# A change to a kernel

A Trainium2 kernel in raw Bass. Each change is traced through the code before it is run; then its result is given, and at the end why.

## The inputs

From the reference program:

~~~python
D_MODEL = 1024
BATCH = 1
SEQ = 256
DEPTH = 2
N_MIXERS = 2
EPS = 1e-6
A_HEADS = 16
A_KV_HEADS = 4
A_HEAD_DIM = D_MODEL // A_HEADS
A_GROUP = A_HEADS // A_KV_HEADS
A_QKV_DIM = (A_HEADS + 2 * A_KV_HEADS) * A_HEAD_DIM
WINDOW = 128
ROPE_THETA = 10000.0
B_HEADS = 8
B_HEAD_DIM = D_MODEL // B_HEADS
B_KEY_DIM = B_HEADS * B_HEAD_DIM
B_IN_DIM = 4 * B_KEY_DIM + 2 * B_HEADS
CONV_WIDTH = 4
CHUNK = 64
D_FF = 3584
N_EXPERTS = 8
TOP_K = 2
kernel_name = "hybrid_swa_sink_gdn_moe"
_drawn_inputs = setup_inputs
def setup_inputs(seed: int = 0) -> dict:
    key = jax.random.key(seed)
    ks = iter(jax.random.split(key, 32))
    n_a = (DEPTH + 1) // 2
    n_b = DEPTH // 2
    def normal(shape, scale):
        return jax.random.normal(next(ks), shape, jnp.float32) * scale
    def gain(shape):
        return 1.0 + 0.02 * jax.random.normal(next(ks), shape, jnp.float32)
    x = jax.random.normal(next(ks), (BATCH, SEQ, D_MODEL), jnp.float32)
    dt = jnp.exp(jax.random.uniform(next(ks), (n_b, B_HEADS), jnp.float32, math.log(1e-3), math.log(1e-1)))
    dt_bias = dt + jnp.log(-jnp.expm1(-dt))
    a_log = jnp.log(jax.random.uniform(next(ks), (n_b, B_HEADS), jnp.float32, 1.0, 16.0))
    return {
        'x': x,
        'a_norm': gain((n_a, D_MODEL)),
        'a_w_qkv': normal((n_a, D_MODEL, A_QKV_DIM), D_MODEL ** -0.5),
        'a_b_qkv': normal((n_a, A_QKV_DIM), 0.02),
        'a_sinks': normal((n_a, A_HEADS), 1.0),
        'a_w_o': normal((n_a, A_HEADS * A_HEAD_DIM, D_MODEL), (A_HEADS * A_HEAD_DIM) ** -0.5),
        'f_norm': gain((n_a, D_MODEL)),
        'f_w_gate': normal((n_a, D_MODEL, D_FF), D_MODEL ** -0.5),
        'f_w_up': normal((n_a, D_MODEL, D_FF), D_MODEL ** -0.5),
        'f_w_down': normal((n_a, D_FF, D_MODEL), D_FF ** -0.5),
        'b_norm': gain((n_b, D_MODEL)),
        'b_w_in': normal((n_b, D_MODEL, B_IN_DIM), D_MODEL ** -0.5),
        'b_conv_w': normal((n_b, CONV_WIDTH, 3 * B_KEY_DIM), CONV_WIDTH ** -0.5),
        'b_a_log': a_log,
        'b_dt_bias': dt_bias,
        'b_o_norm': gain((n_b, B_HEAD_DIM)),
        'b_w_o': normal((n_b, B_KEY_DIM, D_MODEL), B_KEY_DIM ** -0.5),
        'm_norm': gain((n_b, D_MODEL)),
        'm_w_router': normal((n_b, D_MODEL, N_EXPERTS), D_MODEL ** -0.5),
        'm_w_gate': normal((n_b, N_EXPERTS, D_MODEL, D_FF), D_MODEL ** -0.5),
        'm_w_up': normal((n_b, N_EXPERTS, D_MODEL, D_FF), D_MODEL ** -0.5),
        'm_w_down': normal((n_b, N_EXPERTS, D_FF, D_MODEL), D_FF ** -0.5),
        'final_norm': gain((D_MODEL,)),
    }
def setup_inputs(seed=0):
    import zlib
    import numpy as np
    out = dict(_drawn_inputs(seed))
    spreads = {}
    factors = {}
    for name, (base, spread) in spreads.items():
        noise = np.random.default_rng([zlib.crc32(name.encode()), seed]).standard_normal(out[name].shape)
        drawn = base * np.exp(spread * noise) if base else spread * noise
        out[name] = __import__('jax').numpy.asarray(drawn.astype(out[name].dtype))
    for name, factor in factors.items():
        out[name] = (out[name] * factor).astype(out[name].dtype)
    return out
~~~

## The kernel

This version passes the check below. Parts that the changes do not touch are left out, as marked.

~~~python
import concourse.bass as bass
from concourse import mybir
from contextlib import ExitStack
import numpy as np
D = 1024
T = 256
TT = T // 128
KD = D // 128
F = 3584
CH = 512
NC = F // CH
E = 8
# ... lines 13 to 22 left out
RAW = 6
SPLIT = 3
SUB = 2048
# ... lines 26 to 35 left out
def per_partition_columns(a_norm, f_norm, b_norm, m_norm, conv_w, w_in, w_router):
    gains = [np.asarray(g, np.float32)[0].reshape(KD, 128).T for g in (a_norm, f_norm, b_norm, m_norm)]
    taps = np.asarray(conv_w, np.float32)[0].reshape(TAPS * 24, 128).T
    wide = np.concatenate([np.asarray(w_in, np.float32)[0][:, 4096:4112], np.asarray(w_router, np.float32)[0]], 1)
# ... lines 40 to 63 left out
def hybrid_kernel(nc, x, a_w_qkv, a_b_qkv, a_sinks, a_w_o, f_w_gate, f_w_up, f_w_down,
# ... lines 65 to 74 left out
    with ExitStack() as ctx:
# ... lines 76 to 78 left out
        def sem(name):
            if name not in sems:
                sems[name] = ctx.enter_context(nc.semaphore(name))
            return sems[name]
        sb("pad_weights", [128, 224])
        WH = sb("w_high", [128, SPLIT, SUB], f32r)
        WL = sb("w_low", [128, SPLIT, SUB], f32r)
        W = sb("w_raw", [128, RAW, SUB])
# ... lines 87 to 98 left out
        cols = col_w[:, 0:128]
# ... lines 100 to 126 left out
        with ExitStack() as c:
            cv = sb("cv", [128, 24, T], c=c)
            with ExitStack() as c2:
                WL4 = sb("w_o_low", [128, SUB], f32r, c=c2)
# ... lines 131 to 138 left out
            with ExitStack() as c2:
                WH4 = sb("w_o_high", [128, SUB], f32r, c=c2)
# ... lines 141 to 145 left out
            (ba_b, ba_a, t_a, t_b, beta, gate, gcum, egc, kdec, egn, sso, rso) = (
                sb(n, HS, c=c) for n in ("ba_b", "ba_a", "t_a", "t_b", "beta", "gate", "gcum", "egc",
                                         "kdec", "egn", "sso", "rso"))
# ... lines 149 to 200 left out
        GDN_COLS = (2, 3, 0, 1, 4, 5, 6, 7)
        def halves(s):
            return slice(HALF * s, HALF * s + HALF)
# ... lines 204 to 211 left out
        w_in = [sem(f"w_in{i}") for i in range(RAW)]
        hi_done, lo_done = sem("hi_done"), sem("lo_done")
# ... lines 214 to 234 left out
        def raw_view(slot, kind):
            if kind == "cols":
                return W[:, slot, :].rearrange("p (k c) -> p k c", k=4)
            return W[:, slot, :].rearrange("p (f c) -> p f c", f=2)
        def fetch(sp, n, r, kind, src):
# ... lines 240 to 245 stand in the diff
                act.wait_ge(w_used, n - SPLIT + 1 + r * RAW)
            nc.scalar.activation(WH[:, n % SPLIT, :], W[:, n % RAW, :], ACT.Copy).then_inc(hi_done, 1)
        def split_low(dve, n, r=0):
            dve.wait_ge(hi_done, n + 1 + r * RAW)
            nc.vector.tensor_tensor(WL[:, n % SPLIT, :], W[:, n % RAW, :], WH[:, n % SPLIT, :].bitcast(f32),
                                    ALU.subtract).then_inc(lo_done, 1)
        def high_low(n, blocks):
            w = "p (k c) -> p k c"
            return (WH[:, n % SPLIT, :].rearrange(w, k=blocks), WL[:, n % SPLIT, :].rearrange(w, k=blocks))
# ... lines 255 to 258 left out
        def col_src(w, cb, half):
            return w.rearrange("(k p) c -> p k c", p=128)[:, 4 * half:4 * half + 4, cb * CH:(cb + 1) * CH]
        block = ctx.enter_context(nc.Block())
        @block.sync
        def _(sp):
            def fetch_cols(n, w, blocks):
                for cb in range(blocks):
                    for half in range(2):
                        fetch(sp, n, 0, "cols", col_src(w, cb, half))
                        n += 1
            def ffn_stream(n0, r0, gate, up, down, loop_r):
# ... lines 270 to 276 left out
                for i, (w, half) in enumerate(((g, 0), (g, 1), (u, 0), (u, 1))):
                    fetch(sp, n0 + i, r0, "cols", block_of(w, half, 0))
                with sp.Fori(0, NC - 1) as i:
                    r = loop_r(i)
                    for k, (w, half) in enumerate(((g, 0), (g, 1), (u, 0), (u, 1))):
                        fetch(sp, n0 + 4 + k, r, "cols", block_of(w, half, i + 1))
                    for half in range(2):
                        fetch(sp, n0 + 8 + half, r, "rows", d[:, ds(4 * i + 2 * half, 2), :])
                for half in range(2):
                    fetch(sp, n0 + SUBS_FFN - 2 + half, r0, "rows", d[:, 4 * (NC - 1) + 2 * half:4 * (NC - 1) + 2 * half + 2, :])
            x_v = x[0].rearrange("(t p) d -> p t d", p=128)
            for t in range(TT):
                sp.dma_start(h[:, t], x_v[:, t]).then_inc(sem(f"x_in{t}"), 16)
            sp.dma_start(cst[:, 0:128], consts[:, 0:128]).then_inc(sem("ident_in"), 16)
# ... lines 291 to 296 stand in the diff
                for half in range(2):
                    for cb in range(2):
                        fetch(sp, base["att"] + 6 + 2 * half + cb, 0, "cols", col_src(a_w_o[0], cb, half))
            if "ffn" in stages:
                ffn_stream(base["ffn"], 0, f_w_gate, f_w_up, f_w_down, lambda i: i)
            if "gdn" in stages:
                for c, cb in enumerate(GDN_COLS):
                    for half in range(2):
                        fetch(sp, base["gdn"] + 2 * c + half, 0, "cols", col_src(b_w_in[0], cb, half))
                fetch_cols(base["gdn"] + 16, b_w_o[0], D // CH)
            if "moe" in stages:
                n0 = base["moe"]
                def fetch_block(n, r, m):
                    if n >= RAW:
                        sp.wait_ge(lo_done, n - RAW + 1 + r * RAW)
                    sp.dma_start(W[:, n % RAW, :], m_w_blocks[m] if isinstance(m, int) else m_w_blocks[ds(m, 1)].rearrange("a p c -> p (a c)"))\
                        .then_inc(w_in[n % RAW], 16)
                def job(j, e):
                    for k in range(4):
                        fetch_block(n0 + k, j * NC, e * SUBS_FFN + k)
                    with sp.Fori(0, NC - 1) as i:
# ... lines 318 to 323 left out
                with sp.Fori(0, E * NC - 1) as q:
# ... lines 325 to 328 left out
                sp.wait_ge(sem("jobs_done"), 1)
                njobs = sp.value_load(jobs[0:1, NJ:NJ + 1], min_val=E, max_val=JOBS)
                with sp.Fori(E, JOBS) as j:
                    with sp.If(j < njobs):
                        e = sp.value_load(jobs[0:1, ds(j + 1, 1)], min_val=0, max_val=E - 1)
                        job(j, e)
            out_v = out[0].rearrange("(t p) d -> p t d", p=128)
            for t in range(TT):
                sp.wait_ge(sem("fin_done"), t + 1)
                sp.dma_start(out_v[:, t], fin[:, t]).then_inc(sem("stored"), 16)
            sp.wait_ge(sem("stored"), 16 * TT)
        @block.gpsimd
        def _(pool):
# ... lines 342 to 347 left out
            def norm(name):
                n = norm_no[name]
                for t in range(TT):
                    s = slice(t, t + 1)
# ... lines 352 to 360 left out
            def list_jobs():
# ... lines 362 to 369 left out
                link(G.tensor_tensor(offs[:], opos[:], iota8, ALU.subtract))
# ... lines 371 to 421 left out
            def deltanet_pool():
# ... lines 423 to 427 left out
                for t in range(TT):
                    G.tensor_tensor(E_[:, t], over_heads(C("mask_t"), BH), per_head(gcum[:, t], 128), ALU.subtract)\
# ... lines 430 to 463 left out
                for l in range(2, LEVELS):
# ... lines 465 to 472 left out
                    if l == 4:
                        G.tensor_tensor(k_tok[:, 0], k_tok[:, 0], per_head(kdec[:, 0], BD), ALU.mult).then_inc(sem("kd_done"), 1)
# ... lines 475 to 484 left out
            for st in ("att", "ffn", "gdn", "moe"):
                if st not in stages:
                    continue
                norm(st)
                if st == "att":
                    pool.wait_ge(w_in[1], 16)
                    pool.dma_start(bias[:], a_b_qkv[0].partition_broadcast(128)).then_inc(loaded_att, 16)
                    pool.dma_start(sinks[:], a_sinks[0].partition_broadcast(128)).then_inc(loaded_att, 16)
                    pool.wait_ge(lo_done, base["att"] + 4)
# ... lines 494 to 498 left out
                if st != "gdn":
                    continue
# ... lines 501 to 503 left out
        def _(act):
# ... lines 505 to 512 left out
            def small_high():
                act.wait_ge(sem("cols_in"), 16)
                nc.scalar.activation(sw[:, :, 0], small_w, ACT.Copy).then_inc(sem("swH_done"), 1)
# ... lines 516 to 523 left out
            def turn(name, scaled):
# ... lines 525 to 527 left out
                for b in range(4):
                    act.wait_ge(xt_ps, 4 * m + b + 1)
                    for kk in range(2):
                        k = 2 * b + kk
                        scale = cols[:, 8 * NORM_COL[name] + k:8 * NORM_COL[name] + k + 1] if scaled else 1.0
                        last = nc.scalar.activation(xH[:, k, :], PS[:, 4 + b, 256 * kk:256 * kk + 256], ACT.Copy, scale=scale)
# ... lines 534 to 538 left out
            def turn_tile(name, t):
                b0, m = TILE_BANK[name, t], TILE_NO[name, t]
                for b in range(2):
                    act.wait_ge(sem("tile_ps"), 2 * m + b + 1)
                    nc.scalar.activation(xH[:, 4 * b:4 * b + 4, 128 * t:128 * t + 128],
                                         PS[:, b0 + b, :].rearrange("p (k c) -> p k c", k=4), ACT.Copy).then_inc(sem("tile_high"), 1)
            def attention(n0):
                f0 = base["ffn"]
                def evict_qk(i, t, bank):
                    act.wait_ge(sem("qkT_ps"), 2 * i + t + 1)
                    b = (8, 0, 4)[i]
                    nc.scalar.activation(qkT[:, b:b + 4, 128 * t:128 * t + 128], PS[:, bank, :].rearrange("p (b c) -> p b c", b=4),
                                         ACT.Copy, scale=1.0 if i == 0 else AD ** -0.5).then_inc(sem("qkT_done"), 1)
                def exps(a):
# ... lines 553 to 556 left out
                    for hh in range(AG):
                        last = nc.scalar.activation(prob[:, a % 2, hh, 0:nk], PS[:, 2 + 2 * (a % 2) + hh % 2, hh // 2 * nk:hh // 2 * nk + nk],
                                                    ACT.Exp, bias=negm[:, a, hh:hh + 1])
                    last.then_inc(sem("exp_done"), 1)
                def sink_exp(a):
                    act.wait_ge(sem("sink_in"), a + 1)
                    nc.scalar.activation(sink_e[:, a], sink_e[:, a], ACT.Exp).then_inc(sem("sink_exp"), 1)
                def probs_out(a):
# ... lines 565 to 567 left out
                        act.wait_ge(sem("pv_ps"), a - 1)
                    nc.scalar.activation(probT[:, a % 2, 0:AG * (t + 1), :],
                                         PS[:, 6:7 + t, :].rearrange("p b (n q) -> p (b n) q", q=128), ACT.Copy)\
                        .then_inc(sem("probT_done"), 1)
                def o_high(half, t):
                    act.wait_ge(sem("tile_ps"), 2 * half + t + 1)
# ... lines 574 to 585 stand in the diff
                for n in range(3, 6):
                    split_high(act, n0 + n)
                evict_qk(0, 0, 4)
                evict_qk(0, 1, 5)
                split_high(act, n0 + 6)
# ... lines 591 to 633 left out
            def ffn(n0):
# ... lines 635 to 638 left out
                def turned(c):
                    for t in range(TT):
                        act.wait_ge(sem("f_turn_ps"), 2 * c + t + 1)
                        nc.scalar.activation(faH[:, t], PS[:, 6 + t, :].rearrange("p (f q) -> p f q", f=4), ACT.Copy)\
# ... lines 643 to 656 left out
            def deltanet(n0):
# ... lines 658 to 668 left out
                def first_tap(c):
                    act.wait_ge(w_used, n0 + 2 * c + 2)
                    cb = GDN_COLS[c]
                    for f in range(4):
                        w = 32 + 24 * (TAPS - 1) + 4 * cb + f
                        last = nc.scalar.activation(cv[:, 4 * cb + f, :], PS[:, 2 * (c % 2) + f // 2, T * (f % 2):T * (f % 2) + T],
                                                    ACT.Copy, scale=cols[:, w:w + 1])
                    last.then_inc(sem("tap0_done"), 1)
                def silu(c):
                    act.wait_ge(sem("taps_done"), c + 1)
                    cb = GDN_COLS[c]
                    nc.scalar.activation(cv[:, 4 * cb:4 * cb + 4, :], cv[:, 4 * cb:4 * cb + 4, :], ACT.Silu)\
# ... lines 681 to 690 left out
                def turned_back(j):
                    dst = (kT, qT)[j // 2][:, 4 * (j % 2):4 * (j % 2) + 4, :]
                    act.wait_ge(sem("tT_ps"), j + 1)
                    nc.scalar.activation(dst, PS[:, A:A + 2, :].rearrange("p b (n q) -> p (b n) q", q=T), ACT.Copy)\
                        .then_inc(sem("tT_done"), 1)
                def decay_exp(t):
                    act.wait_ge(sem("decay_in"), t + 1)
                    nc.scalar.activation(E_[:, t], E_[:, t], ACT.Exp).then_inc(sem("decay_done"), 1)
# ... lines 699 to 702 left out
                act.wait_ge(sem("gate_in"), 1)
                link(nc.scalar.activation(t_a[:], t_a[:], ACT.Exp))
                nc.scalar.activation(t_a[:], t_a[:], ACT.Ln, bias=1.0)
                nc.scalar.activation(beta[:], ba_b[:], ACT.Exp, scale=-1.0)
                nc.scalar.activation(nega[:], hpar[:, 0], ACT.Exp).then_inc(sem("gate_exp"), 1)
# ... lines 708 to 714 stand in the diff
                squares(0)
                split_high(act, n0 + 7)
                silu(1)
# ... lines 718 to 724 stand in the diff
                silu(2)
                split_high(act, n0 + 10)
                first_tap(3)
                decay_exp(1)
                squares(2)
# ... lines 730 to 741 left out
                def v_evict(c):
# ... lines 743 to 745 left out
                    nc.scalar.activation(v_tok[:, :, h0:h0 + 4, :], PS[:, b:b + 2, :].rearrange("p t (n d) -> p t n d", d=BD), ACT.Copy)\
# ... lines 747 to 757 left out
                def left(l, t):
                    n = 2 * (l - 1) + t
                    act.wait_ge(sem("yn_ps"), n + 1)
                    nc.scalar.activation(Y[0:HALF, t], half_bank((CC, B)[t], 0), ACT.Copy).then_inc(sem("y_left"), 1)
                def new_x(l, t):
# ... lines 763 to 765 left out
                        act.wait_ge(sem("xf_zero"), 1)
                    for s in range(2):
                        dst = X[halves(s), t] if l < LEVELS - 1 else XF[halves(s), t, :, halves(s)]
                        last = nc.scalar.activation(dst, half_bank(A, s), ACT.Copy)
                    last.then_inc(sem("x_done"), 1)
                for l in range(1, LEVELS):
# ... lines 772 to 782 stand in the diff
                for t in range(TT):
                    act.wait_ge(sem("x12_ps"), t + 1)
                    nc.scalar.activation(XF[0:HALF, t, :, HALF:128], PS[0:HALF, (CC, B)[t] + 1, :].rearrange("p (n q) -> p n q", q=HALF),
                                         ACT.Copy).then_inc(sem("x12_done"), 1)
                for k, (dst, b) in enumerate(((x0_s, Z), (s1_s, A), (x1_s, A))):
                    act.wait_ge(sem("scan_ps"), 2 * k + 1)
                    nc.scalar.activation(dst[:, 0:4, :], pair(b)[:, 0:4, :], ACT.Copy).then_inc(sem("scan_left"), 1)
                    if k == 0:
                        act.wait_ge(w_in[(n0 + 19) % RAW], 16 * ((n0 + 19) // RAW + 1))
                        nc.scalar.activation(WH4[:], W[:, (n0 + 19) % RAW, :], ACT.Copy).then_inc(hi_done, 1)
# ... lines 793 to 803 left out
            def experts(n0):
                act.dma_start(w_fin[:], bcast(final_norm)).then_inc(sem("w_fin_in"), 16)
                def rows_high(t):
                    act.wait_ge(xs_done, TT * norm_no["moe"] + t + 1)
                    nc.scalar.activation(xsH[:, t], xs[:, t], ACT.Copy).then_inc(sem("xsH_done"), 1)
                def all_gate_high(t):
# ... lines 810 to 813 left out
                    nc.scalar.activation(ysH[:, CH * t:CH * t + CH], PS[:, 2 + t, :], ACT.Copy).then_inc(sem("all_gate_high"), 1)
# ... lines 815 to 826 left out
                for b in range(2):
                    act.wait_ge(sem("gathered_ps"), b + 1)
                    nc.scalar.activation(xH[:, 4 * b:4 * b + 4, 0:128], PS[:, 6 + b, :].rearrange("p (k c) -> p k c", k=4), ACT.Copy)\
# ... lines 830 to 833 left out
                nc.scalar.activation(w1[:], gap[:], ACT.Exp).then_inc(sem("gap_exp"), 1)
                def turned_in(j):
                    act.wait_ge(sem("gather_ps"), j + 1)
                    for b in range(2):
                        last = nc.scalar.activation(xH[:, 4 * b:4 * b + 4, 0:128], PS[:, 5 + b, :].rearrange("p (k c) -> p k c", k=4), ACT.Copy)
# ... lines 839 to 842 left out
                def turned(q):
                    act.wait_ge(sem("m_turn_ps"), q + 1)
                    nc.scalar.activation(maH[:], PS[:, 4, :].rearrange("p (f q) -> p f q", f=4), ACT.Copy)\
                        .then_inc(sem("m_high_done"), 1)
                def y_out(j):
                    act.wait_ge(w_used, n0 + 4 + (j + 1) * NC * RAW)
                    act.wait_ge(sem("y_stored"), 16 * Y_CLEAR + 16 * j)
                    nc.scalar.activation(ys[:].rearrange("p (b n) -> p b n", b=2), PS[:, 2:4, :], ACT.Copy).then_inc(sem("ys_out"), 1)
                def y_high(n, r):
                    act.wait_ge(w_used, n + r * RAW)
                    nc.scalar.activation(ysH[:].rearrange("p (b n) -> p b n", b=2), PS[:, 2:4, :], ACT.Copy)\
# ... lines 854 to 900 left out
                ffn(base["ffn"])
            if "gdn" in stages:
                deltanet(base["gdn"])
            if "moe" in stages:
                experts(base["moe"])
# ... lines 906 to 912 stand in the diff
                for b in range(4):
                    for kk in range(2):
                        for t in range(TT):
                            k = 2 * b + kk
                            last = nc.tensor.transpose(PS[:, 4 + b, 256 * kk + 128 * t:256 * kk + 128 * t + 128],
                                                       src[:, t, 128 * k:128 * k + 128], ident)
# ... lines 919 to 921 left out
            def tokens_by_columns(name, n, bank, cb):
                for half in range(2):
                    pe.wait_ge(lo_done, n + half + 1)
                    wh, wl = high_low(n + half, 4)
                    for t in range(TT):
                        for kk in range(4):
                            k = 4 * half + kk
                            if cb == 0 and t == 0:
# ... lines 930 to 933 left out
            def small_projection(o, t, which):
                width = which.stop - which.start
                for k in range(KD):
                    c = slice(128 * t, 128 * t + 128)
# ... lines 938 to 940 left out
            def turn_tile(name, src, t, ready, value):
                b0 = TILE_BANK[name, t]
                pe.wait_ge(ready, value)
                for b in range(2):
                    for kk in range(4):
                        k = 4 * b + kk
                        last = nc.tensor.transpose(PS[:, b0 + b, 128 * kk:128 * kk + 128], src[:, t, 128 * k:128 * k + 128], ident)
                    last.then_inc(sem("tile_ps"), 1)
            def attention(n0):
# ... lines 950 to 959 stand in the diff
                                   wh[:, kk], wl[:, kk], k == 0, k == KD - 1)
                    if t == 1:
                        last.then_inc(w_used, 1)
                    elif half == 1:
                        last.then_inc(sem("piece_ps"), 1)
# ... lines 965 to 970 left out
                def scores(a):
# ... lines 972 to 980 left out
                    for hh in range(AG):
                        hd = AG * g + hh
                        r = slice(64 * (hd % 2), 64 * (hd % 2) + 64)
# ... lines 984 to 1017 left out
                def out_piece(half, t, cb, bank):
                    n = n0 + 6 + 2 * half + cb
                    pe.wait_ge(lo_done, n + 1)
# ... lines 1021 to 1089 left out
            def ffn(n0):
                def first_gate(half, t):
                    pe.wait_ge(lo_done, n0 + half + 1)
                    pe.wait_ge(sem("tile_low"), 2 * TILE_NO["ffn", t] + half + 1)
                    wh, wl = high_low(n0 + half, 4)
                    for kk in range(4):
                        k = 4 * half + kk
                        last = mm3(PS[:, t, :], xH[:, k, 128 * t:128 * t + 128], xL[:, k, 128 * t:128 * t + 128],
                                   wh[:, kk], wl[:, kk], k == 0, k == KD - 1)
                    if t:
                        last.then_inc(w_used, 1)
# ... lines 1101 to 1108 stand in the diff
                    for half in range(2):
                        pe.wait_ge(lo_done, n + half + 1 + r * RAW)
                        if half == 0 and free is not None:
                            pe.wait_ge(free, value)
                        wh, wl = high_low(n + half, 4)
# ... lines 1114 to 1126 left out
                def down(n, r, c):
                    for half in range(2):
                        pe.wait_ge(lo_done, n + half + 1 + r * RAW)
# ... lines 1130 to 1147 left out
            def deltanet(n0):
                A, B, CC, Z = 4, 6, 2, 0
                turn("gdn", xs, xs_done, 2 * (norm_no["gdn"] + 1))
                def conv(c, half):
                    n = n0 + 2 * c + half
                    pe.wait_ge(lo_done, n + 1)
# ... lines 1154 to 1156 left out
                    for f in range(4):
                        for kk in range(4):
# ... lines 1159 to 1161 left out
                            col = slice(128 * f, 128 * f + 128)
# ... lines 1163 to 1165 left out
                def tokens(c):
                    cb = GDN_COLS[c]
# ... lines 1168 to 1175 left out
                    for t in range(TT):
                        for hh in range(4):
                            last = nc.tensor.transpose(PS[:, b + t, 128 * hh:128 * hh + 128],
                                                       cv[:, 4 * cb + hh, 128 * t:128 * t + 128], ident)
                        last.then_inc(sem("tok_ps"), 1)
                def turn_back(j):
                    src = (k_tok, q_tok)[j // 2]
                    pe.wait_ge(sem("tok_done"), 2 * j + 2)
                    for hh in range(4):
                        for t in range(TT):
                            col = T * (hh % 2) + 128 * t
                            last = nc.tensor.transpose(PS[:, A + hh // 2, col:col + 128], src[:, t, 4 * (j % 2) + hh, :], ident)
# ... lines 1188 to 1195 left out
                def key_key(t):
                    c = slice(128 * t, 128 * t + 128)
                    heads(A, lambda o, hh: nc.tensor.matmul(o, kT[:, hh, c], kT[:, hh, c], start=True, stop=True)).then_inc(sem("kk_ps"), 1)
                def key_query(t, b):
                    c = slice(128 * t, 128 * t + 128)
                    heads(b, lambda o, hh: nc.tensor.matmul(o, kT[:, hh, c], qT[:, hh, c], start=True, stop=True)).then_inc(sem("kq_ps"), 1)
                def gate_piece(c, half, t, k0, k1):
                    n = n0 + 12 + 2 * c + half
                    pe.wait_ge(lo_done, n + 1)
# ... lines 1205 to 1208 left out
                                   wh[:, kk], wl[:, kk], k == 0, k == KD - 1)
                    if t == TT - 1 and k1 == 4:
                        last.then_inc(w_used, 1)
                conv(0, 0)
                conv(0, 1)
# ... lines 1214 to 1227 stand in the diff
                pe.wait_ge(sem("gcum_done"), 1)
                gate_rows(0, B)
                conv(2, 1)
                tokens(1)
                pe.wait_ge(sem("tok_done"), 2)
# ... lines 1233 to 1374 left out
                def project(t, i, bank):
# ... lines 1376 to 1379 left out
                    if t == 0:
                        pe.wait_ge(lo_done, n0 + 17 + i)
# ... lines 1382 to 1401 left out
            def logits(t):
                pe.wait_ge(sem("swL_done"), 1)
                pe.wait_ge(sem("tile_low"), 2 * TILE_NO["moe", t] + 2)
                small_projection(PS[:, 4 + t, 0:2 * E], t, slice(16, 16 + E)).then_inc(sem("logit_ps"), 1)
            def experts(n0):
                def all_gate(t, half):
                    pe.wait_ge(lo_done, n0 + half + 1)
# ... lines 1409 to 1416 left out
                def gather(t):
                    pe.wait_ge(sem("xsL_done"), t + 1)
                    pe.wait_ge(sem("pick0_done"), t + 1)
                    for k in range(KD):
                        o = PS[:, 6 + k // 4, 128 * (k % 4):128 * (k % 4) + 128]
                        c = slice(128 * k, 128 * k + 128)
# ... lines 1423 to 1428 left out
                nc.tensor.matmul(PS[:, 4, 64:64 + E], C("before"), sel[:, 0], start=True, stop=True).then_inc(sem("place_ps"), 1)
# ... lines 1430 to 1436 left out
                nc.tensor.matmul(PS[:, 5, 64:64 + E], C("before"), sel[:, 1], start=False, stop=True)
# ... lines 1438 to 1441 left out
                for t in range(TT):
                    pe.wait_ge(sem("all_gate_low"), t + 1)
                    cols_t = slice(CH * t, CH * t + CH)
# ... lines 1445 to 1448 left out
                def gate_up(n, r, bank):
                    for half in range(2):
                        pe.wait_ge(lo_done, n + half + 1 + r * RAW)
# ... lines 1452 to 1462 left out
                def down(n, r, first, last_chunk):
                    for half in range(2):
                        pe.wait_ge(lo_done, n + half + 1 + r * RAW)
# ... lines 1466 to 1555 left out
        def _(dve):
# ... lines 1557 to 1562 left out
            def small_low():
                dve.wait_ge(sem("swH_done"), 1)
                V.tensor_tensor(sw[:, :, 1], small_w, sw[:, :, 0].bitcast(f32), ALU.subtract).then_inc(sem("swL_done"), 1)
# ... lines 1566 to 1570 left out
            def turn(name, scaled):
                m = turn_no[name]
                for b in range(4):
                    dve.wait_ge(xh_done, 4 * m + b + 1)
                    for kk in range(2):
                        k = 2 * b + kk
                        scale = cols[:, 8 * NORM_COL[name] + k:8 * NORM_COL[name] + k + 1] if scaled else 1.0
                        last = V.scalar_tensor_tensor(out=xL[:, k, :], in0=PS[:, 4 + b, 256 * kk:256 * kk + 256], scalar=scale,
                                                      in1=xH[:, k, :].bitcast(f32), op0=ALU.mult, op1=ALU.subtract)
                    last.then_inc(xl_done, 1)
            def add_to_h(bank, t, cb):
                return V.tensor_tensor(h[:, t, cb * CH:(cb + 1) * CH], PS[:, bank, :], h[:, t, cb * CH:(cb + 1) * CH], ALU.add)
            def turn_tile(name, t):
                b0, m = TILE_BANK[name, t], TILE_NO[name, t]
                for b in range(2):
                    dve.wait_ge(sem("tile_high"), 2 * m + b + 1)
                    k = slice(4 * b, 4 * b + 4)
                    c = slice(128 * t, 128 * t + 128)
                    V.tensor_tensor(xL[:, k, c], PS[:, b0 + b, :].rearrange("p (k c) -> p k c", k=4), xH[:, k, c].bitcast(f32),
                                    ALU.subtract).then_inc(sem("tile_low"), 1)
            def attention(n0):
# ... lines 1592 to 1598 stand in the diff
                small_low()
                split_low(dve, n0 + 2)
                dve.wait_ge(loaded_att, 32)
                dve.wait_ge(sem("cst_in"), 16)
                link(V.tensor_scalar(nsinks[:], sinks[:], -1.0, None, ALU.mult))
                cos = C("cos").rearrange("p (t d) -> p t d", t=TT)
                sin = C("sin").rearrange("p (t a d) -> p t a d", t=TT, a=2)
                def biased(i, t):
                    cb = (2, 0, 1)[i]
# ... lines 1608 to 1613 left out
                    link(V.tensor_tensor(qkv[:, t, 0:w], PS[:, bank, 0:w], bias[:, cb * CH:cb * CH + w], ALU.add))
                    if i == 0:
                        V.tensor_tensor(vals[:, t, :, 0:AD], PS[:, bank, w:CH].rearrange("p (g d) -> p g d", g=AKV),
                                        bias[:, cb * CH + w:cb * CH + CH].rearrange("p (g d) -> p g d", g=AKV), ALU.add)
# ... lines 1618 to 1660 left out
                def o_low(half, t):
                    dve.wait_ge(sem("tile_high"), 2 * half + t + 1)
                    k, c = slice(4 * half, 4 * half + 4), slice(128 * t, 128 * t + 128)
                    V.tensor_tensor(xL[:, k, c], PS[:, 0, :].rearrange("p (k c) -> p k c", k=4), xH[:, k, c].bitcast(f32),
                                    ALU.subtract).then_inc(sem("tile_low"), 1)
                def added(half, t, cb):
                    if t:
                        dve.wait_ge(w_used, n0 + 6 + 2 * half + cb + 1)
                    else:
                        dve.wait_ge(sem("piece_ps"), 3 + 2 * half + cb + 1)
                    bank = 2 + 2 * t + cb if half else 0
                    add_to_h(bank, t, cb).then_inc(h_done if half and cb else sem("piece_read"), 1)
# ... lines 1673 to 1743 left out
            def ffn(n0):
# ... lines 1745 to 1749 left out
                def turned(c):
                    for t in range(TT):
                        dve.wait_ge(sem("f_high_done"), 2 * c + t + 1)
                        V.tensor_tensor(faL[:, t], PS[:, 6 + t, :].rearrange("p (f q) -> p f q", f=4), faH[:, t].bitcast(f32),
                                        ALU.subtract).then_inc(sem("f_low_done"), 1)
# ... lines 1755 to 1782 left out
            def deltanet(n0):
# ... lines 1784 to 1788 left out
                def taps(c):
                    dve.wait_ge(sem("tap0_done"), c + 1)
                    cb = GDN_COLS[c]
                    for j in range(1, TAPS):
                        for f in range(4):
                            w = 32 + 24 * (TAPS - 1 - j) + 4 * cb + f
                            o = cv[:, 4 * cb + f, j:T]
                            at = T * (f % 2)
                            last = V.scalar_tensor_tensor(out=o, in0=PS[:, 2 * (c % 2) + f // 2, at:at + T - j], scalar=cols[:, w:w + 1],
# ... lines 1798 to 1814 left out
                    dve.wait_ge(sem("kk_ps"), t + 1)
                    for s in range(2):
                        last = V.tensor_tensor(Uc[halves(s), t], pair(A)[halves(s), :, halves(s)], E_[halves(s), t, :, halves(s)], ALU.mult)
                    last.then_inc(sem("u_done"), 1)
                    V.tensor_tensor(U12[0:HALF, t], pair(A)[0:HALF, :, HALF:128], E_[0:HALF, t, :, HALF:128], ALU.mult)\
                        .then_inc(sem("u_read"), 1)
# ... lines 1821 to 1827 stand in the diff
                link(V.tensor_reduce(ba_a[:], ba[:, :, 1], AX.X, ALU.add))
                link(V.tensor_tensor(ba_a[:], ba_a[:], hpar[:, 1].unsqueeze(1).broadcast_to([128, TT, BH]), ALU.add))
                link(V.tensor_scalar(t_b[:], ba_a[:], -1.0, None, ALU.mult))
                V.tensor_tensor(t_a[:], ba_a[:], t_b[:], ALU.min).then_inc(sem("gate_in"), 1)
                split_low(dve, n0 + 5)
                dve.wait_ge(sem("gate_exp"), 1)
                V.tensor_scalar(beta[:], beta[:], 1.0, None, ALU.add)
                link(V.scalar_tensor_tensor(out=t_b[:], in0=ba_a[:], scalar=0.0, in1=t_a[:], op0=ALU.max, op1=ALU.add))
                V.scalar_tensor_tensor(out=gate[:], in0=t_b[:], scalar=-1.0, in1=nega[:].unsqueeze(1).broadcast_to([128, TT, BH]),
                                       op0=ALU.mult, op1=ALU.mult)
# ... lines 1838 to 1844 stand in the diff
                normed(0)
                split_low(dve, n0 + 7)
# ... lines 1847 to 1853 stand in the diff
                normed(1)
                split_low(dve, n0 + 9)
                split_low(dve, n0 + 10)
                taps(3)
                normed(2)
                split_low(dve, n0 + 11)
# ... lines 1860 to 1877 left out
                for t in range(TT):
                    dve.wait_ge(sem("m0t_ps"), t + 1)
                    for s in range(2):
                        last = V.tensor_tensor(Y[halves(s), t], eyes(s), half_bank((CC, B)[t], s), ALU.subtract)
                    last.then_inc(sem("y0_done"), 1)
                for l in range(1, LEVELS):
                    for t in range(TT):
                        dve.wait_ge(sem("y_ps"), 2 * (l - 1) + t + 1)
                        for s in range(2):
                            last = V.tensor_tensor(Zt[halves(s), t], eyes(s), half_bank((CC, B)[t], s), ALU.subtract)
                        last.then_inc(sem("zt_done"), 1)
# ... lines 1889 to 1899 stand in the diff
                    V.tensor_scalar(Zt[HALF:128, t], PS[HALF:128, (CC, B)[t], :].rearrange("p (n q) -> p n q", q=HALF), -1.0, None, ALU.mult)\
                        .then_inc(sem("cross_done"), 1)
                def right(k, dst, b):
                    dve.wait_ge(sem("scan_ps"), 2 * k + 2)
                    V.tensor_copy(dst[:, 4:8, :], pair(b)[:, 4:8, :]).then_inc(sem("scan_right"), 1)
                def gated(t, b):
                    dve.wait_ge(sem("rso_done"), t + 1)
                    if t == 0:
                        dve.wait_ge(sem("zw_done"), 1)
                    for hh in range(BH):
                        zh = z[:, t, BD * hh:BD * hh + BD]
# ... lines 1911 to 1916 stand in the diff
                    dve.wait_ge(sem("ks_ps"), hg + 1)
                    hs = slice(4 * hg, 4 * hg + 4)
                    V.tensor_tensor(v_tok[:, 1, hs, :], v_tok[:, 1, hs, :], pair(B)[:, hs, :], ALU.add).then_inc(sem("r_done"), 1)
                right(2, x1_s, A)
                gated(0, CC)
                turn_tile("gdn_o", 0)
                gated(1, Z)
                dve.wait_ge(hi_done, n0 + 20)
                V.tensor_tensor(WL4[:], W[:, (n0 + 19) % RAW, :], WH4[:].bitcast(f32), ALU.subtract).then_inc(lo_done, 1)
                turn_tile("gdn_o", 1)
                dve.wait_ge(sem("o_proj_ps"), 1)
                for cb in range(2):
                    last = add_to_h(CC + cb, 0, cb)
                last.then_inc(h_done, 1)
            def experts(n0):
# ... lines 1932 to 1937 left out
                def rows_low(t):
                    dve.wait_ge(sem("xsH_done"), t + 1)
                    V.tensor_tensor(xsL[:, t], xs[:, t], xsH[:, t].bitcast(f32), ALU.subtract).then_inc(sem("xsL_done"), 1)
                def all_gate_low(t):
                    dve.wait_ge(sem("all_gate_high"), t + 1)
                    c = slice(CH * t, CH * t + CH)
                    V.tensor_tensor(ysL[:, c], PS[:, 2 + t, :], ysH[:, c].bitcast(f32), ALU.subtract).then_inc(sem("all_gate_low"), 1)
# ... lines 1945 to 1955 left out
                def first_slots(t):
# ... lines 1957 to 1962 left out
                    if t:
                        V.tensor_copy(total[:], PS[:, 4 + t, 72:72 + E])
                        V.tensor_tensor(gap[:], top[:, :, 1], top[:, :, 0], ALU.subtract).then_inc(sem("placed"), 1)
# ... lines 1966 to 1972 left out
                for cb in range(2):
                    last = add_to_h(cb, 1, cb)
# ... lines 1975 to 1986 left out
                for b in range(2):
                    dve.wait_ge(sem("gathered_high"), b + 1)
                    V.tensor_tensor(xL[:, 4 * b:4 * b + 4, 0:128], PS[:, 6 + b, :].rearrange("p (k c) -> p k c", k=4),
                                    xH[:, 4 * b:4 * b + 4, 0:128].bitcast(f32), ALU.subtract).then_inc(sem("gathered_low"), 1)
# ... lines 1991 to 1993 left out
                def picks(e, shift):
                    for t in range(TT):
                        last = V.tensor_scalar(pick[:, t], C("iota")[:, shift] if isinstance(shift, slice)
# ... lines 1997 to 2000 left out
                def turned_in(j):
                    dve.wait_ge(sem("gather_high"), j + 1)
                    for b in range(2):
                        last = V.tensor_tensor(xL[:, 4 * b:4 * b + 4, 0:128], PS[:, 5 + b, :].rearrange("p (k c) -> p k c", k=4),
                                               xH[:, 4 * b:4 * b + 4, 0:128].bitcast(f32), ALU.subtract)
# ... lines 2006 to 2015 left out
                def add(c, e):
                    dve.wait_ge(sem("back_ps"), c + 1)
                    dve.wait_ge(sem("added"), 4 * (LAST + 1) + 4 * c)
                    for t in range(TT):
                        for b in range(2):
                            col = slice(CH * b, CH * b + CH)
# ... lines 2022 to 2027 left out
                def y_low(c):
                    dve.wait_ge(sem("ys_high"), c + 1)
                    V.tensor_tensor(ysL[:].rearrange("p (b n) -> p b n", b=2), PS[:, 2:4, :],
                                    ysH[:].bitcast(f32).rearrange("p (b n) -> p b n", b=2), ALU.subtract).then_inc(sem("ys_low"), 1)
# ... lines 2032 to 2035 left out
                def turned(q):
                    dve.wait_ge(sem("m_high_done"), q + 1)
                    V.tensor_tensor(maL[:], PS[:, 4, :].rearrange("p (f q) -> p f q", f=4), maH[:].bitcast(f32),
                                    ALU.subtract).then_inc(sem("m_low_done"), 1)
# ... lines 2040 to 2061 left out
                picks(LAST, slice(0, 128))
# ... lines 2063 to 2078 left out
                with dve.Fori(E, JOBS) as j:
                    with dve.If(j < njobs):
                        r0 = j * NC
                        e = dve.value_load(jobs[0:1, ds(j + 1, 1)], min_val=0, max_val=E - 1)
                        picks(e, slice(128, 256))
# ... lines 2084 to 2112 left out
_INS = ['x', 'a_w_qkv', 'a_b_qkv', 'a_sinks', 'a_w_o', 'f_w_gate', 'f_w_up', 'f_w_down',
        'b_w_in', 'b_a_log', 'b_dt_bias', 'b_o_norm', 'b_w_o', 'f_norm', 'm_norm', 'm_w_blocks', 'final_norm']
def expert_blocks(gate, up, down):
    g = gate.reshape(E, 2, 4, 128, NC, CH).transpose(0, 4, 1, 3, 2, 5).reshape(E, NC, 2, 128, SUB)
    u = up.reshape(E, 2, 4, 128, NC, CH).transpose(0, 4, 1, 3, 2, 5).reshape(E, NC, 2, 128, SUB)
    d = down.reshape(E, NC, 2, 2, 128, D).transpose(0, 1, 2, 4, 3, 5).reshape(E, NC, 2, 128, SUB)
    blocks = np.zeros((E * NC + 1, 6, 128, SUB), np.float32)
    blocks[:E * NC, 0:2] = g.reshape(E * NC, 2, 128, SUB)
    blocks[:E * NC, 2:4] = u.reshape(E * NC, 2, 128, SUB)
    blocks[1:, 4:6] = d.reshape(E * NC, 2, 128, SUB)
    return blocks.reshape(6 * (E * NC + 1), 128, SUB)
# ... lines 2124 to 2142 left out
~~~

## The check

Each version is built for the chip and then run in the instruction-level simulator with its race detector on. The run must end, and the outputs must be finite and agree with the reference within bounds. A version can fail by a data race, a semaphore race, a deadlock, NaN or inf, wrong values, a read of memory that it has not written, or a refusal by the build. The simulator fills memory that was never written with NaN and refuses most reads of bytes that still belong to an earlier tile.

## Change 1, to the kernel above

~~~diff
--- before.py
+++ after.py
@@ -240,6 +240,20 @@
             if n >= RAW:
                 sp.wait_ge(lo_done, n - RAW + 1 + r * RAW)
             sp.dma_start(raw_view(n % RAW, kind), src).then_inc(w_in[n % RAW], 16)
+        HALF_SUB = SUB // 2
+        def fetch_first(sp, src):
+            view = raw_view(0, "cols")
+            sp.dma_start(view[:, 0:2], src[:, 0:2]).then_inc(sem("ident_in"), 16)
+            sp.dma_start(view[:, 2:4], src[:, 2:4]).then_inc(w_in[0], 16)
+        def first_high(act):
+            act.wait_ge(sem("ident_in"), 32)
+            nc.scalar.activation(WH[:, 0, 0:HALF_SUB], W[:, 0, 0:HALF_SUB], ACT.Copy).then_inc(sem("first_high"), 1)
+            act.wait_ge(w_in[0], 16)
+            nc.scalar.activation(WH[:, 0, HALF_SUB:SUB], W[:, 0, HALF_SUB:SUB], ACT.Copy).then_inc(hi_done, 1)
+        def first_low(dve):
+            for ready, done, c in ((sem("first_high"), sem("first_low"), slice(0, HALF_SUB)), (hi_done, lo_done, slice(HALF_SUB, SUB))):
+                dve.wait_ge(ready, 1)
+                nc.vector.tensor_tensor(WL[:, 0, c], W[:, 0, c], WH[:, 0, c].bitcast(f32), ALU.subtract).then_inc(done, 1)
         def split_high(act, n, r=0):
             act.wait_ge(w_in[n % RAW], 16 * (n // RAW + 1) + r * 16)
             if n >= SPLIT:
@@ -291,6 +305,9 @@
             if "att" in stages:
                 for i, cb in enumerate((2, 0, 1)):
                     for half in range(2):
+                        if (i, half) == (0, 0):
+                            fetch_first(sp, col_src(a_w_qkv[0], cb, half))
+                            continue
                         fetch(sp, base["att"] + 2 * i + half, 0, "cols", col_src(a_w_qkv[0], cb, half))
                         if (i, half) == (1, 0):
                             sp.dma_start(cst[:, 128:], consts[:, 128:]).then_inc(sem("cst_in"), 16)
@@ -574,12 +591,12 @@
                     nc.scalar.activation(xH[:, 4 * half:4 * half + 4, 128 * t:128 * t + 128],
                                          PS[:, 0, :].rearrange("p (k c) -> p k c", k=4), ACT.Copy).then_inc(sem("tile_high"), 1)
                 norm("att")
-                split_high(act, n0)
+                first_high(act)
                 turn("att", True)
                 split_high(act, n0 + 1)
                 split_high(act, n0 + 2)
                 small_high()
-                act.wait_ge(sem("ident_in"), 16)
+                act.wait_ge(sem("ident_in"), 32)
                 nc.scalar.activation(eyeR[:], ident, ACT.Copy)
                 act.wait_ge(sem("cst_in"), 16)
                 nc.scalar.activation(maskR[:], over_heads(C("att"), 2), ACT.Copy).then_inc(sem("mask_in"), 1)
@@ -708,7 +725,7 @@
                 silu(0)
                 split_high(act, n0 + 6)
                 first_tap(1)
-                act.wait_ge(sem("gcum_ps"), 1)
+                act.wait_ge(sem("gates_ps"), 2)
                 gp = PS[:, B, 96:128].rearrange("p (a t h) -> p a t h", a=2, t=TT)
                 nc.scalar.activation(gcum[:], gp[:, 0], ACT.Copy)
                 nc.scalar.activation(egc[:], gp[:, 0], ACT.Exp).then_inc(sem("gcum_done"), 1)
@@ -718,7 +735,7 @@
                 split_high(act, n0 + 8)
                 first_tap(2)
                 act.wait_ge(sem("kdec_in"), 1)
-                nc.scalar.activation(kdec[:], kdec[:], ACT.Exp).then_inc(sem("kdec_exp"), 1)
+                nc.scalar.activation(kdec[:], kdec[:], ACT.Exp).then_inc(sem("gate_exp"), 1)
                 decay_exp(0)
                 squares(1)
                 split_high(act, n0 + 9)
@@ -772,11 +789,12 @@
                     for t in range(TT):
                         left(l, t)
                         new_x(l, t)
+                    if l == 1:
+                        split_high(act, n0 + 16)
                     if l == 2:
                         gate_silu(1)
-                        split_high(act, n0 + 16)
-                        split_high(act, n0 + 17)
-                        split_high(act, n0 + 18)
+                    if l in (3, 4):
+                        split_high(act, n0 + 14 + l)
                 for j in range(2):
                     act.wait_ge(sem("tg_ps"), j + 1)
                     nc.scalar.activation((kT, qT)[j][:, :, 128:256], pair(Z), ACT.Copy).then_inc(sem("tg_done"), 1)
@@ -906,7 +924,7 @@
             norm("fin")
         @block.tensor
         def _(pe):
-            pe.wait_ge(sem("ident_in"), 16)
+            pe.wait_ge(sem("ident_in"), 32)
             def turn(name, src, ready, value):
                 m = turn_no[name]
                 pe.wait_ge(ready, value)
@@ -950,10 +968,15 @@
                 turn("att", xs, xs_done, 2 * (norm_no["att"] + 1))
                 def qkv_piece(i, half, t, bank):
                     n = n0 + 2 * i + half
-                    pe.wait_ge(lo_done, n + 1)
+                    if n:
+                        pe.wait_ge(lo_done, n + 1)
+                    else:
+                        pe.wait_ge(sem("first_low"), 1)
                     wh, wl = high_low(n, 4)
                     for kk in range(4):
                         k = 4 * half + kk
+                        if n == 0 and kk == 2:
+                            pe.wait_ge(lo_done, 1)
                         if i == 0 and t == 0:
                             x_ready("att", k)
                         last = mm3(PS[:, bank, :], xH[:, k, 128 * t:128 * t + 128], xL[:, k, 128 * t:128 * t + 128],
@@ -1101,8 +1124,8 @@
                 x0 = TT * norm_no["ffn"]
                 turn_tile("ffn", xs, 0, xs_done, x0 + 1)
                 first_gate(0, 0)
+                first_gate(1, 0)
                 turn_tile("ffn", xs, 1, xs_done, x0 + 2)
-                first_gate(1, 0)
                 first_gate(0, 1)
                 first_gate(1, 1)
                 def gate_up(n, r, bank, free, value):
@@ -1214,14 +1237,14 @@
                 pe.wait_ge(sem("swL_done"), 1)
                 for t in range(TT):
                     last = small_projection(PS[:, B, 32 * t:32 * t + 32], t, slice(0, 16))
-                last.then_inc(sem("ba_ps"), 1)
+                last.then_inc(sem("gates_ps"), 1)
                 conv(1, 0)
                 conv(1, 1)
                 pe.wait_ge(sem("gate_done"), 1)
                 for i, m in enumerate(("tri", "ones")):
                     last = nc.tensor.matmul(PS[:, B, 96 + 16 * i:112 + 16 * i], C(m), gate[:].rearrange("p t h -> p (t h)"),
                                             start=True, stop=True)
-                last.then_inc(sem("gcum_ps"), 1)
+                last.then_inc(sem("gates_ps"), 1)
                 tokens(0)
                 conv(2, 0)
                 pe.wait_ge(sem("kdec_in"), 1)
@@ -1592,7 +1615,7 @@
                 norm("att")
                 f0 = base["ffn"]
                 V.memset(vals[:, :, :, AD:AD + 1], 1.0)
-                split_low(dve, n0)
+                first_low(dve)
                 dve.wait_ge(sem("cols_in"), 16)
                 turn("att", True)
                 split_low(dve, n0 + 1)
@@ -1821,7 +1844,7 @@
                 split_low(dve, n0 + 3)
                 split_low(dve, n0 + 4)
                 taps(0)
-                dve.wait_ge(sem("ba_ps"), 1)
+                dve.wait_ge(sem("gates_ps"), 1)
                 dve.wait_ge(loaded_gdn, 48)
                 ba = PS[:, B, 0:64].rearrange("p (t s w h) -> p t w h s", t=TT, s=2, w=2)
                 V.tensor_reduce(ba_b[:], ba[:, :, 0], AX.X, ALU.add)
@@ -1838,7 +1861,7 @@
                 V.reciprocal(beta[:], beta[:]).then_inc(sem("gate_done"), 1)
                 split_low(dve, n0 + 6)
                 taps(1)
-                dve.wait_ge(sem("gcum_ps"), 1)
+                dve.wait_ge(sem("gates_ps"), 2)
                 dve.wait_ge(sem("gcum_done"), 1)
                 V.tensor_tensor(kdec[:], PS[:, B, 112:128].rearrange("p (t h) -> p t h", t=TT), gcum[:], ALU.subtract)\
                     .then_inc(sem("kdec_in"), 1)
@@ -1847,7 +1870,7 @@
                 exponent(0, B)
                 split_low(dve, n0 + 8)
                 taps(2)
-                dve.wait_ge(sem("kdec_exp"), 1)
+                dve.wait_ge(sem("gate_exp"), 2)
                 V.tensor_tensor(kdec[:], kdec[:], beta[:], ALU.mult)
                 V.tensor_scalar(egn[:], egc[:], -1.0, None, ALU.mult).then_inc(sem("kdec_done"), 1)
                 exponent(1, A)
@@ -1889,11 +1912,8 @@
                     for t in range(TT if l < LEVELS - 1 else 0):
                         dve.wait_ge(sem("yn_ps"), 2 * (l - 1) + t + 1)
                         V.tensor_copy(Y[HALF:128, t], half_bank((CC, B)[t], 1)).then_inc(sem("y_right"), 1)
-                    if l == 2:
-                        split_low(dve, n0 + 16)
-                        split_low(dve, n0 + 17)
-                    if l == 3:
-                        split_low(dve, n0 + 18)
+                    if l in (2, 4):
+                        split_low(dve, n0 + 15 + l // 2)
                 for t in range(TT):
                     dve.wait_ge(sem("cross_ps"), t + 1)
                     dve.wait_ge(sem("xn_ps"), 2 * (LEVELS - 2) + t + 1)
@@ -1911,6 +1931,7 @@
                         last = V.scalar_tensor_tensor(out=zh, in0=pair(b)[:, hh, :], scalar=rso[:, t, hh:hh + 1], in1=zh,
                                                       op0=ALU.mult, op1=ALU.mult)
                     last.then_inc(sem("o_read"), 1)
+                split_low(dve, n0 + 18)
                 right(0, x0_s, Z)
                 right(1, s1_s, A)
                 for hg in range(2):
~~~

### Trace

1. The hunks, in order.
 - Helpers `fetch_first`, `first_high` and `first_low` split block 0 into two halves. They touch W slot 0, WH/WL slot 0, `ident_in`, `w_in[0]`, `first_high`, `first_low`, `hi_done` and `lo_done`.
 - SP uses `fetch_first` for (i, half) = (0, 0).
 - ACT calls `first_high`, and its `ident_in` wait goes from 16 to 32.
 - ACT waits `gates_ps` 2 instead of `gcum_ps` 1. The kdec exponential increments `gate_exp` instead of `kdec_exp`.
 - ACT level loop: split 16 after l=1, 17 after l=3, 18 after l=4.
 - PE waits `ident_in` 32. `qkv_piece` waits `first_low`, then `lo_done` 1 at kk 2.
 - PE ffn: `first_gate(1, 0)` goes ahead of `turn_tile("ffn", xs, 1, ...)`.
 - PE increments `gates_ps` twice, in place of `ba_ps` and `gcum_ps`.
 - DVE calls `first_low` and takes the renamed waits. It splits 16 at l=2, 17 at l=4, and 18 before `right(0, ...)`.

2. Does `ident_in` become ambiguous with two DMAs in flight? The increments are `cst[:, 0:128]` (+16) and `view[:, 0:2]` (+16). The Trainium skill's DMA page says an intermediate value does not tell which bytes landed when transfers share a semaphore. Every printed wait is now 32 (`first_high`, ACT before `eyeR`, PE at its start), and 32 is the sum of both complete transfers. No printed wait remains at 16. That closes it.

3. Is `w_in[0]` still consistent? The second half adds 16, so `first_high`'s wait at 16 means k 2 and 3 have landed. Block 6 brings it to 32, which matches `16 * (6 // 6 + 1)`. Only one of the two halves counts here, as needed. Block 6's fetch waits `lo_done` 1. That is the increment of DVE's second subtract, which follows its first on a strict FIFO and also follows both ACT copies through `hi_done`. Slot 0 is free by then.

4. Shapes. `raw_view(0, "cols")` is [128, 4, 512], so `view[:, 0:2]` covers columns 0 to 1023, which is `HALF_SUB`. The source `col_src` is [128, 4, 512] sliced the same way. On PE, `high_low(n, 4)` makes wh[:, 0] and wh[:, 1] columns 0 to 1023 and wh[:, 2] onward the second half. The copy and the subtract keep the former dtypes and memory on the same engines, so they are legal.

5. Can PE read unwritten WL/WH at block 0? For t=0, `n` is 0, so PE waits `first_low` 1. DVE set that after reading WH half 0, so WH half 0 is written as well. kk 0 and 1 run. At kk 2 it waits `lo_done` 1, which is block 0's second half. For t=1 both are already true. For n=1 the wait is `lo_done` 2, as before. This needs `base["att"]` to be 0, as `fetch_first` hard-wires slot 0 and att is the first stage. The accumulation group merely pauses between matmuls.

6. Reuse of WH slot 0: block 3 needs `w_used` 1, given at the t=1 piece of block 0. `first_low` reads `hi_done` >= 1, an ACT-only counter going 1, 2, 3 in queue order. `first_high` and `first_low` each have one producer. Could the start cycle? SP issues x, ident, then the weight halves without a wait. Up to `first_high` ACT waits only DMAs, DVE's `first_low` waits ACT, and PE's transposes wait DMA and `xs_done`. There is no cycle.

7. `gates_ps`: PE increments after `small_projection`, giving 1, and after the tri/ones matmuls, giving 2. DVE waits 1 before reading ba. The second increment needs `gate_done`, which DVE gives after that read. ACT and DVE wait 2 for gcum. One producer in program order, so each threshold names one event.

8. `gate_exp`: ACT gives 1 at `nega` and 2 at the kdec exponential. DVE waits 1 before `beta`, and 2 before `kdec * beta`. ACT's second increment needs `kdec_in`, which DVE signals later than its first wait. Both thresholds are met by ACT alone.

9. Semaphore count: three names go (`ba_ps`, `gcum_ps`, `kdec_exp`) and three come (`first_high`, `first_low`, `gates_ps`). No growth.

10. The ffn reorder. `first_gate(1, 0)` waits `lo_done` n0+2 and `tile_low` 2*TILE_NO["ffn", 0] + 2. The tile wait concerns tile 0's second half, which comes from `turn_tile` 0, already issued. Could `lo_done` n0+2 depend on tile 1's turn? ACT's split of block n0+1 needs `w_used` n0-1, produced by attention. Both ACT and DVE attention bind `f0 = base["ffn"]`, which suggests those splits sit in attention, ahead of tile 1's turn. The exact lines are left out, so a small risk stays. Data: tile 1's transposes go to their own `TILE_BANK`, bank 0 carries on its own group with start only at k == 0, and `w_used` is incremented only at t=1, in unchanged order.

11. GDN splits on ACT. Block 16 after l=1 waits `w_used` n0+14, meaning gate block n0+13 is finished. The level loop is printed whole and holds only `gate_silu(1)`, so gate column 0 is consumed before the loop, which implies n0+12 and n0+13 are done. Block 17 after l=3 needs n0+15 and block 18 after l=4 needs n0+16. Both follow `gate_silu(1)` at l=2, which reads the column made from n0+14 and n0+15. The raw fetches need `lo_done` n0+11, 12 and 13, all older. Hence no slot wait looks to a later event.

12. GDN splits on DVE. l=2 gives 15+1 = 16, l=4 gives 15+2 = 17, then 18 before `right(0, ...)`. Waits on `hi_done`: n0+17 (ACT after l=1), n0+18 (after l=3), n0+19 (after l=4). ACT reaches each without needing this same DVE step: its l=2 work needs DVE's l=2 `zt_done`, issued ahead of the split. The order 16, 17, 18, 19 is kept on both counters, with WH4/WL4 last at n0+20.

13. Does something need `lo_done` sooner? PE's `project` at t=0 waits n0+17+i, up to n0+20, and works on the `gdn_o` tiles. Those follow `gated(0, CC)`, after split 18. SP's fetches of moe blocks n0+20 to n0+23 wait `lo_done` n0+15 to n0+18, merely later in time. WL slot of 18 was read by gate block 15, closed through `hi_done` after `w_used` n0+16.

14. The riskiest new access is PE's early read of half of block 0, closed by `pe.wait_ge(sem("first_low"), 1)` and `pe.wait_ge(lo_done, 1)` at kk 2. The residue is the unseen place of the f0+1 split and any unseen wait on a renamed semaphore. The forecast is that the version passes.

Verdict before the run: it passes the check (chance of passing: 86 in 100).

### Result

The version passed the check. It also gave the right result on a Trainium2 chip.

## Why change 1 passed

A near version failed with a semaphore race:

~~~text
SemaphoreRace: PE (I-1784) waits for semaphore $120 ident_in >= 16, which can be met by SP (I-54) (incremented it to 16) and also by SP (I-55) (incremented it to 32): on hardware the wait may pass after either.
~~~

From that version to this one:

~~~diff
--- before.py
+++ after.py
@@ -597,5 +597,5 @@
                 split_high(act, n0 + 2)
                 small_high()
-                act.wait_ge(sem("ident_in"), 16)
+                act.wait_ge(sem("ident_in"), 32)
                 nc.scalar.activation(eyeR[:], ident, ACT.Copy)
                 act.wait_ge(sem("cst_in"), 16)
@@ -925,5 +925,5 @@
         @block.tensor
         def _(pe):
-            pe.wait_ge(sem("ident_in"), 16)
+            pe.wait_ge(sem("ident_in"), 32)
             def turn(name, src, ready, value):
                 m = turn_no[name]
~~~

The easiest place to break is `ident_in`. SP raises it by 16 for `cst[:, 0:128]`, and `fetch_first` now raises it by 16 again for `view[:, 0:2]`, with no wait between the two DMAs. PE needs the identity for its transposes, and ACT copies it into `eyeR`. At a threshold of 16, increments from either transfer can satisfy the wait. The near version kept `>= 16` in both places. Its message names the PE wait and says that either SP (I-54) or SP (I-55) can meet it. The message does not name the ACT wait. ACT had already passed `act.wait_ge(sem("ident_in"), 32)` in `first_high`, so its data was in place.

The rule comes from the message, and the Trainium skill's DMA page gives the reason. Each DMA posts its 16 from engines that finish independently, so an intermediate value of a shared semaphore does not say which bytes landed. 32 is the full sum of both transfers, so `pe.wait_ge(sem("ident_in"), 32)` can mean only that both are complete.

The other half-block reads hold as well. PE waits `first_low` before kk 0 and `lo_done` 1 at kk 2, and `w_in[0]` counts only the second half, so block 6 still finds 32.

The trace in hindsight. The forecast was right. Step 2 decided it: it added the two 16s and found every printed wait at 32. 

Some steps rested on left-out lines. Step 10 inferred from `f0 = base["ffn"]` that the split of the second ffn block is issued within attention. Step 11 took the first gate column as consumed before the level loop. Steps 11 and 12 assumed that `LEVELS` exceeds 4, without which the ACT split of block 18 would not be issued. Step 6 did not see the body of ACT's `norm`. The simulator pass settles these for order and deadlock in that run. The separate chip result shows only that the output there was right.

To carry over. When a second DMA is made to increment a semaphore that already counts another unordered DMA, check that every wait on it, on each engine, asks for the full sum of both, unless that engine is already ordered after both transfers, by its own wait or through another engine's signal.
